# A change to a kernel

A Trainium2 kernel in raw Bass. Each change is traced through the code before it is run; then its result is given, and at the end why.

## The inputs

From the reference program:

~~~python
D_MODEL = 1024
BATCH = 1
SEQ = 256
DEPTH = 1
N_META = 16
BLOCK = 128
D_FF = 2816
EPS = 1e-6
NEG_INF = -1e30
MLA_HEADS = 8
MLA_Q_RANK = 256
MLA_KV_RANK = 128
MLA_NOPE_DIM = 64
MLA_ROPE_DIM = 32
MLA_QK_DIM = MLA_NOPE_DIM + MLA_ROPE_DIM
MLA_V_DIM = 64
ROPE_THETA = 10000.0
FOX_HEADS = 8
FOX_HEAD_DIM = 64
D_MIX = MLA_HEADS * MLA_V_DIM + FOX_HEADS * FOX_HEAD_DIM
IN_SPLITS = (MLA_Q_RANK, MLA_KV_RANK, MLA_ROPE_DIM, 3 * FOX_HEADS * FOX_HEAD_DIM, FOX_HEADS)
D_IN = sum(IN_SPLITS)
HG_HEADS = 8
HG_DK = 128
HG_DV = D_MODEL // HG_HEADS
HG_KW = HG_HEADS * HG_DK
HG_VW = HG_HEADS * HG_DV
HG_CHUNK = 32
CONV_WIDTH = D_MODEL
CONV_K = 31
IN_SIZES = (HG_KW, HG_KW, HG_VW, HG_VW, CONV_WIDTH, CONV_WIDTH, D_MODEL, D_MODEL)
IN_SPLITS_2 = tuple(int(s) for s in np.cumsum(IN_SIZES)[:-1])
N_IN = sum(IN_SIZES)
PEER_HEADS = 8
PEER_NKEYS = 128
PEER_EXPERTS = PEER_NKEYS * PEER_NKEYS
PEER_DQ = 256
PEER_TOPK = 16
PEER_BLOCK = 128
_drawn_inputs = setup_inputs
def setup_inputs(seed=0):
    out = dict(first_inputs(seed))
    for name, value in second_inputs(seed + 1).items():
        if name != "x":
            out[name + "_2"] = value
    return out
def setup_inputs(seed=0):
    import zlib
    import numpy as np
    out = dict(_drawn_inputs(seed))
    spreads = {}
    factors = {'g_ffn1': 5.328,
     'g_mix': 5.182,
     'g_cq': 8.0,
     'g_ckv': 8.0,
     'g_q_mla': 8.0,
     'g_k_mla': 8.0,
     'g_q_fox': 8.0,
     'g_k_fox': 8.0,
     'g_ffn2': 6.301,
     'ada_b_2': 3.912,
     'norm1_g_2': 8.0,
     'hg_norm_g_2': 45.881,
     'conv_b_2': 64.0,
     'conv_ln_g_2': 64.0,
     'conv_ln_b_2': 64.0,
     'norm2_g_2': 59.456,
     'final_g_2': 7.932}
    for name, (base, spread) in spreads.items():
        noise = np.random.default_rng([zlib.crc32(name.encode()), seed]).standard_normal(out[name].shape)
        drawn = base * np.exp(spread * noise) if base else spread * noise
        out[name] = jnp.asarray(drawn.astype(out[name].dtype))
    for name, factor in factors.items():
        out[name] = (out[name] * factor).astype(out[name].dtype)
    return out
~~~

## The kernel

This version passes the check below. Parts that the changes do not touch are left out, as marked.

~~~python
from contextlib import ExitStack
import numpy as np
import concourse.bass as bass
from concourse import mybir
F32 = mybir.dt.float32
F32R = mybir.dt.float32r
U32 = mybir.dt.uint32
ACT = mybir.ActivationFunctionType
ALU = mybir.AluOpType
AX_X = mybir.AxisListType.X
P = 128
D = 1024
KT = D // P
SEQ = 256
N_META = 16
T = N_META + SEQ
X0 = N_META
TT = SEQ // P
D_FF = 2816
FT = D_FF // P
EPS = 1e-6
HEADS = 8
QK = 96
NOPE = 64
ROPE = 32
HD = 64
PE_ROW = 64
FL_ROW = 96
CONV_K = 31
PAD = CONV_K - 1
TOPK = 16
NKEYS = 128
RING = 4
BLOCKS = 16
PIECE = BLOCKS * P
HALF = PIECE // 2
ADA_Q = 4
ADA_W = 6 * D // ADA_Q
WIDE = 64
ARENA_SLOTS = 11
SLOTS = ARENA_SLOTS + 2
HEAD_ROWS = TT * TOPK
ROWS = HEADS * HEAD_ROWS
GROUP = 4
SINGLE = ROWS - 3 * GROUP
GROUPS = [slice(n, n + GROUP) for n in range(0, SINGLE, GROUP)] + [slice(n, n + 1) for n in range(SINGLE, ROWS)]
RING_HEADS = [4, 5]
HALF_HEADS = {1: (4, 0), 3: (4, 1), 5: (5, 0), 7: (5, 1), 9: (6, 0), 11: (6, 1), 13: (7, 0), 15: (7, 1)}
FIRST_HEADS = 4
HEAD_SLOTS = [3, 4, 0, 8]
SLOT_ORDER = [1, 2, 5, 6, 7, 9, 10] + HEAD_SLOTS
GAIN_AFTER = 16
FINAL_STEPS = 5
HALF_D = D // 2
RESIDUAL_FROM = 44
DIAGS = 8
N_BLOCKS = NKEYS * NKEYS // P
W_IN_BLOCKS = 7
ADA_BLOCKS = 1
BEFORE_ADA = 24
FOX_SCALE = HD ** -0.5
MLA_SCALE = QK ** -0.5
NEG = -1e30
FFN_P = FT + FT * KT // BLOCKS
PARTS = [("ffn1", FFN_P), ("w_in", 8), ("w_out", 4), ("ffn2", FFN_P), ("z", 16), ("zi", 4), ("z_gate", 12),
         ("w_b", 4), ("w_a", 4), ("w_out_2", 4), ("wq", 8)]
BASE = {}
_at = 0
for _name, _n in PARTS:
    BASE[_name] = _at
    _at += _n
N_PIECES = _at
VECS = [("g_ffn1", 8), ("g_mix", 8), ("g_ffn2", 8), ("norm1", 8), ("lb0", 8), ("lb1", 8), ("hg_g", 8),
        ("conv_b", 8), ("ln_g", 8), ("ln_b", 8), ("norm2", 8), ("c", 8), ("ada_b", 48), ("g_cq", 2),
        ("g_ckv", 1), ("g_q", 1), ("g_k", 1), ("g_fq", 1), ("g_fk", 1), ("b_f", 1), ("conv_w", 8 * CONV_K)]
COL = {}
_at = 0
for _name, _n in VECS:
    COL[_name] = _at
    _at += _n
N_COLS = _at
CONSTS = [("ident", P), ("mean_d", P), ("mean_256", P), ("mean_128", P), ("mean_64", P), ("mean_96", P),
          ("ones", P), ("rot", P), ("cos", T), ("sin", T), ("neg_mask", P), ("iota", TOPK), ("sel", HEADS)]
CON = {}
_at = 0
for _name, _n in CONSTS:
    CON[_name] = (_at, _n)
    _at += _n
N_CONSTS = _at
LEVELS = [1, 2, 4, 8, 16, 32, 64, P]
def constants():
    c = np.zeros((P, N_CONSTS), np.float32)
    def put(name, a):
        at = CON[name][0]
        c[:a.shape[0], at:at + a.shape[1]] = a
    put("ident", np.eye(P, dtype=np.float32))
    for name, n in (("mean_d", D), ("mean_256", 256), ("mean_128", 128)):
        put(name, np.full((P, P), 1.0 / n, np.float32))
    put("mean_96", np.full((QK, QK), 1.0 / QK, np.float32))
    put("mean_64", np.kron(np.eye(2), np.full((HD, HD), 1.0 / HD)).astype(np.float32))
    put("ones", np.ones((P, P), np.float32))
    half = ROPE // 2
    rot = np.zeros((QK, QK), np.float32)
    for i in range(half):
        rot[NOPE + half + i, NOPE + i] = -1.0
        rot[NOPE + i, NOPE + half + i] = 1.0
    put("rot", rot)
    freq = (1.0 / (np.float32(10000.0) ** (np.arange(half, dtype=np.float32) / np.float32(half)))).astype(np.float32)
    ang = (np.arange(T, dtype=np.float32)[None, :] * freq[:, None]).astype(np.float32).astype(np.float64)
    cos = np.ones((QK, T), np.float32)
    sin = np.zeros((QK, T), np.float32)
    for at in (NOPE, NOPE + half):
        cos[at:at + half] = np.cos(ang)
        sin[at:at + half] = np.sin(ang)
    put("cos", cos)
    put("sin", sin)
    put("neg_mask", np.where(np.arange(P)[None, :] > np.arange(P)[:, None], NEG, 0.0).astype(np.float32))
    sel = np.zeros((P, HEADS), np.float32)
    for h in range(HEADS):
        sel[FL_ROW + h, h] = 1.0 / FOX_SCALE
    put("sel", sel)
    put("iota", np.broadcast_to(np.arange(TOPK, dtype=np.float32), (P, TOPK)))
    masks = np.zeros((P, len(LEVELS) - 1, 2, HD), np.uint32)
    s = np.arange(P)[:, None]
    for n, b in enumerate(LEVELS[:-1]):
        t = np.arange(P).reshape(-1, 2, b)[:, 1].reshape(1, HD)
        masks[:, n] = (s // b == t // b - 1)[:, None, :]
    return c, masks.reshape(P, -1)
def runs(base, n, peel=0):
    at, out = base, []
    while at < base + n:
        left = base + n - at
        if at % RING == 0 and left >= 2 * RING and at - base >= peel:
            out.append((at, left // RING))
            at += left // RING * RING
        else:
            out.append((at, 0))
            at += 1
    return out
def each_piece(eng, base, n, body, peel=0):
    for at, turns in runs(base, n, peel):
        if not turns:
            body(at, at % RING, at // RING)
            continue
        with eng.Fori(0, turns) as i:
            for slot in range(RING):
                body(i * RING + (at + slot), slot, i + at // RING)
def program(nc, a, out):
    ctx = ExitStack()
    with ctx:
        def sb(name, shape, dt=F32):
            return ctx.enter_context(nc.sbuf_tensor(name, shape, dt))
        def sem(name):
            return ctx.enter_context(nc.semaphore(name))
        pairs = nc.dram_tensor("pairs", (NKEYS * NKEYS, 2 * D), F32, kind="Internal").ap()
        ps = ctx.enter_context(nc.psum_tensor("ps", [P, 8, 512], F32))
        ring = sb("ring", [P, RING, PIECE])
        h = sb("h", [P, KT, T])
        u_all = sb("u", [P, KT * T])
        u = u_all[:, :].rearrange("p (k t) -> p k t", t=T)
        cols = sb("cols", [P, N_COLS])
        con = sb("con", [P, N_CONSTS])
        masks = sb("masks", [P, (len(LEVELS) - 1) * P], U32)
        rstd = sb("rstd", [P, T])
        silu_c = sb("silu_c", [P, KT])
        ada = sb("ada", [P, 48])
        lb = sb("lb", [P, 6, KT])
        gain1 = sb("gain1", [P, KT])
        gain2 = sb("gain2", [P, KT])
        eps = sb("eps", [P, 1])
        warm = sb("warm", [P, 1])[:, :]
        ARENA = 34816
        arena_at = -(-nc.sbuf_base // 32) * 32
        arena = sb("arena", [P, ARENA])
        spot = [0]
        def place(at=None):
            if at is not None:
                spot[0] = at
        def view(*shape):
            n = int(np.prod(shape))
            assert spot[0] + n <= ARENA, (spot[0], n)
            v = arena[:, spot[0]:spot[0] + n]
            spot[0] += n
            names = "abcd"[:len(shape)]
            if len(shape) == 1:
                return v
            return v.rearrange(f"p ({' '.join(names)}) -> p {' '.join(names)}",
                               **dict(zip(names, shape)))
        def parts(name, *shape):
            t = nc.alloc_sbuf_tensor_at(name, [P] + list(shape), F32R, offset=arena_at + 4 * spot[0])
            view(*shape)
            return t[:, :, :], t[:, :, :].bitcast(F32)
        def C(name):
            at, n = CON[name]
            return con[:, at:at + n]
        def V(name, k=0, n=1):
            return cols[:, COL[name] + k:COL[name] + k + n]
# ... lines 198 to 266 left out
        AT = view(HEADS, 3, P)
# ... lines 268 to 377 left out
        kn_done = sem("kn_done")
# ... lines 379 to 385 left out
        rope_step = sem("rope_step")
# ... lines 387 to 461 left out
        PROJ_BANKS = 6
        STAT_BANKS = [0, 0, 0, 0, 3]
        HEAD_BANKS = [3, 4, 5, 7]
        FK_BANKS = [2, 0, 1, 2]
        NORM_BANKS = [0, 1, 2, 6]
        GATES = [ACT.Silu, ACT.Sigmoid, ACT.Sigmoid]
        Z_BANKS = [4, 5, 6, 7]
        GATE_BANKS = [4, 5, 6]
        LN_BANK = 7
        LEVEL_BANKS = [2, 0]
        GAPS = [0]
        GAPS.append(BASE["ffn2"] - BASE["w_out"])
        GAPS.append(GAPS[1] + BASE["w_b"] - BASE["z_gate"])
        def half_number(part, piece, e):
            return (piece - GAPS[part]) * 2 + e
        def w_parts(part):
            return (late_hi, late_lo, late_hi_f) if part == 2 else (w_hi, w_lo, w_hi_f)
        def q_scale(hd, t):
            return qscale[:, t * HEADS + hd:t * HEADS + hd + 1] if hd < HEADS else FOX_SCALE
        NORM_COLS = [slice(0, T), slice(0, T), xc, xc, xc]
        Y_BANKS = [0, 2]
        RING_SLOTS = [(BASE["wq"] + hd - FIRST_HEADS) % RING for hd in RING_HEADS]
        SLOT_AT = SLOT_ORDER * 3 + [ARENA_SLOTS] + SLOT_ORDER + [ARENA_SLOTS + 1]
        while len(SLOT_AT) < ROWS:
            SLOT_AT.append(SLOT_AT[-SLOTS])
        TURN = [SLOT_AT[:n].count(SLOT_AT[n]) for n in range(ROWS)]
        def slot_of(n):
            at = SLOT_AT[n]
            return rows[:, at, :] if at < ARENA_SLOTS else ring[:, RING_SLOTS[at - ARENA_SLOTS], :]
        def landing(n):
            return row_in[SLOT_AT[n]], TURN[n] * 16 + 16
        def held_before(n):
            return max(i for i in range(n) if SLOT_AT[i] == SLOT_AT[n])
        def q_bank(hd):
            return 6 if hd >= FIRST_HEADS else hd % 2 * 2
        def q_pieces(hd):
            return 2 * hd + 2 * TT
        def score_pieces(hd):
            return hd + TT
# ... lines 501 to 551 left out
            def first_head(hd):
                sp.dma_start(rows[:, HEAD_SLOTS[hd], :], a["stream"][BASE["wq"] + hd]).then_inc(first_heads_in, 16)
# ... lines 554 to 617 left out
        def _(act):
            act.dma_start(con[:, :], a["con"]).then_inc(con_in, 16)
            act.dma_start(cols[:, :], a["cols"]).then_inc(cols_in, 16)
            def high(k, piece, slot, turn, e):
# ... lines 622 to 628 left out
            def high2(k, piece, slot, turn):
                for e in range(2):
                    high(k, piece + 2, (slot + 2) % RING, turn + (slot + 2) // RING, e)
# ... lines 632 to 636 left out
            def norm(n, between=()):
                c = NORM_COLS[n]
                w = c.stop - c.start
                if n == 0:
                    act.wait_ge(x_in, 16)
                    act.wait_ge(set_up, 1)
                dst = sq if n < 3 else sq2
                act.activation(warm, eps[:, :], ACT.Sqrt)
                for k in range(KT):
                    if n:
                        act.wait_ge(h_done, KT * (n - 1) + k + 1)
                    act.activation(dst[:, k, 0:w], h[:, k, c], ACT.Square).then_inc(sq_done, 1)
                for part in between:
                    part()
                act.wait_ge(ss_done, n + 1)
                act.activation(rstd[:, 0:w], ps[:, STAT_BANKS[n], 0:w], ACT.Sqrt, bias=eps[:, :]).then_inc(sqrt_done, 1)
            def ffn(k):
                base = BASE["ffn2" if k else "ffn1"]
                w = SEQ if k else T
                def body(piece, slot, turn):
                    act.wait_ge(half_used, half_number(k, piece, 1))
                    act.activation(act_g[:, slot, 0:w], ps[:, 2 * slot, 0:w], ACT.Silu).then_inc(silu_done, 1)
                    high2(k, piece, slot, turn)
                each_piece(act, base, FT, body, peel=0 if k else RING)
                each_piece(act, base + FT, FFN_P - FT - 1, lambda *piece: high2(k, *piece))
# ... lines 662 to 778 left out
            def forget_or_query(piece, slot, turn):
                z_copy((piece - BASE["z"]) * 2, ACT.Copy, piece, slot, turn)
            def gate_copy(i):
                act.wait_ge(z_mm, i + 1)
                act.activation(gates[:, i // KT, i % KT, :], ps[:, GATE_BANKS[i % 3], 0:SEQ], GATES[i // KT]).then_inc(z_ev, 1)
# ... lines 784 to 822 left out
            def late(n):
                piece = BASE["w_b"] + n // 2
                high(2, piece, piece % RING, piece // RING, n % 2)
# ... lines 826 to 860 left out
            def tok_copy(n):
                act.wait_ge(tok_mm, n + 1)
                act.activation(hf[:, n // 2, n % 2 * 512:n % 2 * 512 + 512], ps[:, 6 + n % 2, :], ACT.Copy).then_inc(tok_ev, 1)
            def gate_exp(hd):
                act.wait_ge(gate_sub, hd + 1)
                act.activation(own_gate, own_gate, ACT.Exp).then_inc(gate_e, 1)
# ... lines 867 to 871 left out
            def first_scores(t):
                act.wait_ge(sc_mm, t + 1)
                act.activation(own_scores[:, t].rearrange("p e n -> p (e n)"), ps[:, 4, t * SEQ:(t + 1) * SEQ], ACT.Copy
                               ).then_inc(sc_ev, 1)
            def shifted(k):
                act.wait_ge(u_scaled, KT + k + 1)
                act.activation(u[:, k, 0:SEQ], u[:, k, 0:SEQ], ACT.Identity, bias=ada[:, 24 + k:25 + k]).then_inc(u_done, 1)
# ... lines 879 to 883 left out
            def score_copy(hd):
                act.wait_ge(sc_mm, score_pieces(hd))
                act.activation(scores[:, hd].rearrange("p t e n -> p (t e n)"), ps[:, 4 + hd % 2, :], ACT.Copy
                               ).then_inc(sc_ev, 1)
# ... lines 888 to 902 left out
            def mean_root(t):
                act.wait_ge(fin_step, FINAL_STEPS * t + 3)
                act.activation(fin[:, 2 * t + 1:2 * t + 2], fin[:, 2 * t:2 * t + 1], ACT.Sqrt, bias=eps[:, :],
                               scale=1.0 / D).then_inc(fin_act, 1)
# ... lines 907 to 944 left out
        def _(dve):
            steps = {}
            def then(ins, s):
                steps[s.name] = steps.get(s.name, 0) + 1
                ins.then_inc(s, 1)
                dve.wait_ge(s, steps[s.name])
# ... lines 951 to 953 left out
            then(dve.tensor_tensor(lb[:, 2], V("lb1", 0, KT), lb[:, 0], ALU.subtract), lb_step)
            def norm(n, gain, shift=None, split=True):
                c = NORM_COLS[n]
                w = c.stop - c.start
                def u_low(k):
                    dve.wait_ge(u_hi_done, KT * n + k + 1)
                    dve.tensor_tensor(u_lo[:, k, 0:w], u[:, k, 0:w], u_hi_f[:, k, 0:w], ALU.subtract).then_inc(u_lo_done, 1)
                def shifted(k):
                    dve.wait_ge(u_scaled, KT * (n - 3) + k + 1)
                    dve.tensor_scalar(u[:, k, 0:w], u[:, k, 0:w], shift(k), None, ALU.add).then_inc(u_done, 1)
                dve.wait_ge(sqrt_done, n + 1)
                dve.reciprocal(rstd[:, 0:w], rstd[:, 0:w]).then_inc(rstd_done, 1)
                dve.wait_ge(rstd_done, n + 1)
                for k in range(KT):
                    ins = dve.scalar_tensor_tensor(u[:, k, 0:w], h[:, k, c], gain(k), rstd[:, 0:w], ALU.mult, ALU.mult)
                    if shift is None:
                        ins.then_inc(u_done, 1)
                        if k >= 2:
                            u_low(k - 2)
                    else:
                        ins.then_inc(u_scaled, 1)
                        if k:
                            shifted(k - 1)
                        if split and k >= 3:
                            u_low(k - 3)
                if shift is not None:
                    shifted(KT - 1)
                if split:
                    for k in range(KT - 2 if shift is None else KT - 3, KT):
                        u_low(k)
            def low(k, piece, slot):
                half = slot % 2 * 2
                dve.wait_ge(hi_done, half_number(k, piece, 1))
                dve.tensor_tensor(w_lo[:, half, :], ring[:, slot, 0:HALF], w_hi_f[:, half, :], ALU.subtract).then_inc(lo_done, 1)
            def low2(k, piece, slot):
                low(k, piece + 2, (slot + 2) % RING)
# ... lines 990 to 994 left out
            def ffn(k):
                base = BASE["ffn2" if k else "ffn1"]
                w = SEQ if k else T
                def body(piece, slot):
                    f = piece - (base - FT * k)
                    g = act_g[:, slot, 0:w]
                    dve.wait_ge(silu_done, f + 1)
                    dve.wait_ge(half_used, half_number(k, piece, 2))
                    dve.tensor_tensor(g, g, ps[:, 2 * slot + 1, 0:w], ALU.mult).then_inc(glu_made, 1)
                    dve.wait_ge(glu_made, f + 1)
                    dve.tensor_copy(glu_hi[:, bass.ds(piece - base, 1), 0:w].rearrange("p o t -> p (o t)"), g).then_inc(glu_high, 1)
                    dve.wait_ge(glu_high, f + 1)
                    dve.tensor_tensor(glu_lo[:, bass.ds(piece - base, 1), 0:w].rearrange("p o t -> p (o t)"), g,
                                      glu_hi_f[:, bass.ds(piece - base, 1), 0:w].rearrange("p o t -> p (o t)"), ALU.subtract
                                      ).then_inc(glu_done, 1)
                    low2(k, piece, slot)
                if k:
                    each_piece(dve, base, FT, lambda piece, slot, turn: body(piece, slot))
                    for piece in range(base + FT, base + FFN_P - 1):
                        low2(k, piece, piece % RING)
                else:
                    n = FT // (2 * RING)
                    with dve.Fori(0, n) as i:
                        for j in range(2 * RING):
                            body(i * (2 * RING) + j, j % RING)
                            if j % 2:
                                ada_add(i, j // 2)
                    for piece in range(n * 2 * RING, FFN_P):
                        if piece < FT:
                            body(piece, piece % RING)
                        elif piece < FFN_P - 1:
                            low2(k, piece, piece % RING)
                        if piece % 2 and piece < KT * ADA_Q:
                            ada_add(piece // (2 * RING), piece % (2 * RING) // 2)
                c = slice(0, T) if k == 0 else xc
                for m in range(KT):
                    dve.wait_ge(down_done, KT * k + m + 1)
                    dve.scalar_tensor_tensor(h[:, m, c], ps[:, m, 0:w], 0.5, h[:, m, c], ALU.mult, ALU.add
                                             ).then_inc(h_done, 1)
                low2(k, base + FFN_P - 1, (base + FFN_P - 1) % RING)
# ... lines 1035 to 1099 left out
            for hd in range(HEADS):
                dve.wait_ge(kn_mm, hd + 1)
                dve.wait_ge(rope_step, 3 * (4 + hd) + 3)
                dve.tensor_tensor(km[0:QK, hd, :], km[0:QK, hd, :], ps[0:QK, NORM_BANKS[hd % 4], 0:T], ALU.mult
                                  ).then_inc(kn_done, 1)
            dve.wait_ge(f_ln, 1)
# ... lines 1106 to 1154 left out
            TAPS = 2 * (CONV_K - 1)
            tap = [0]
            def unit_made(pair):
                both = slice(2 * pair, 2 * pair + 2)
                dve.wait_ge(z_ev, 4 * (pair + 1))
                dve.tensor_tensor(pad_glu[:, both, PAD:PAD + SEQ], z[:, 0, both], z[:, 1, both], ALU.mult).then_inc(pad_done, 1)
# ... lines 1161 to 1189 left out
            def blocks(x, b, e):
                v = x.rearrange("p h t -> p (h t)").rearrange("p (n e b) -> p n e b", e=2, b=b)
                return v[:, :, e, :]
            def last(x, b, e):
                v = x.rearrange("p h t -> p (h t)").rearrange("p (n e b) -> p n e b", e=2, b=b)
                return v[:, :, e, b - 1:b].broadcast_to([P, KT * SEQ // (2 * b), b])
# ... lines 1196 to 1277 left out
            def tile_made(name, m):
                dve.wait_ge(half_used, half_number(2, BASE[name], m + 1))
# ... lines 1280 to 1288 left out
            def merged_low(m):
                dve.wait_ge(m_hi_done, m + 1)
                dve.tensor_tensor(m_lo[:, m, :], gates[:, 1, m, :], m_hi_f[:, m, :], ALU.subtract).then_inc(m_lo_done, 1)
# ... lines 1292 to 1324 left out
            def step(ins):
                ins.then_inc(tk, 1)
                count[0] += 1
            def passed():
                dve.wait_ge(tk, count[0])
# ... lines 1330 to 1335 left out
            def without(chains, rests):
                for (v, _, src), rest in zip(chains, rests):
                    step(dve.match_replace(rest, v[:, 0:8], src, -3.0e38))
            def of(tiles):
                return slice(tiles[0], tiles[-1] + 1)
            def square(tiles):
                return [P, len(tiles), TOPK, TOPK]
# ... lines 1343 to 1430 left out
            def squared(t):
                then(dve.tensor_tensor_reduce(hf[:, t, :], acc[:, t, :], acc[:, t, :], 1.0, 0.0, ALU.mult, ALU.add,
                                              fin[:, 2 * t:2 * t + 1]), fin_step)
            def scaled(t):
                dve.wait_ge(fin_act, t + 1)
                if t == 0:
                    dve.wait_ge(final_in, 16)
                then(dve.reciprocal(fin[:, 8 + t:9 + t], fin[:, 2 * t + 1:2 * t + 2]), fin_step)
                then(dve.scalar_tensor_tensor(acc[:, t, :], acc[:, t, :], fin[:, 8 + t:9 + t], final_g, ALU.mult, ALU.mult),
                     fin_step)
            for t in range(TT):
                for part in (choose_halves, choose_rest, choose_sums, choose_index):
                    part(0, [t])
            dve.wait_ge(tok_ev, 4)
            parts = (choose_halves, choose_rest, choose_sums, choose_index)
            for g, group in enumerate(GROUPS):
                hd, at = divmod(g, HEAD_ROWS // GROUP)
                for n in range(group.start, group.stop):
                    dot(n)
                    if n == group.start and g and n <= SINGLE:
                        weights(g - 1)
                    if n >= SINGLE:
                        weights(g)
                    if n == ROWS - 11:
                        gained(0)
                    if n == ROWS - 10:
                        added(0)
                    if n == ROWS - 9:
                        squared(0)
                    if n == ROWS - 6:
                        scaled(0)
                if g == 0:
                    gate_made(0)
                if hd < HEADS - 1:
                    if at < len(parts):
                        parts[at](hd + 1)
                    if at == len(parts):
                        gate_made(hd + 1)
            def last_half(half):
                c = slice(half * HALF_D, (half + 1) * HALF_D)
                if half:
                    dve.wait_ge(row_summed, ROWS)
                else:
                    dve.wait_ge(first_half, 1)
                    dve.wait_ge(tok_mm, 4 * TT)
                then(dve.tensor_tensor(acc[:, 1, c], ps[:, Y_BANKS[1] + half, :], y_gain[:, c], ALU.mult), fin_step)
                then(dve.tensor_tensor(acc[:, 1, c], acc[:, 1, c], ps[:, 6 + half, :], ALU.add), fin_step)
            for half in range(2):
                last_half(half)
            for half in range(2):
                c = slice(half * HALF_D, (half + 1) * HALF_D)
                then(dve.tensor_tensor(hf[:, 1, c], acc[:, 1, c], final_g[:, c], ALU.mult), fin_step)
            dve.wait_ge(fin_act, 2)
            then(dve.reciprocal(fin[:, 9:10], fin[:, 7:8]), fin_step)
            dve.wait_ge(end_act, 3)
            dve.tensor_scalar(acc[:, 1, 0:HALF_D], hf[:, 1, 0:HALF_D], fin[:, 9:10], None, ALU.mult).then_inc(half_out, 1)
        @block.tensor
        def _(pe):
            def parts_ready(k, piece, e):
                if e:
                    pe.wait_ge(used, piece + 1)
                else:
                    pe.wait_ge(lo_done, piece + (1 - GAPS[k]))
            def split_tile(dst, k, piece, slot, e, w, ready=None, x=(u_hi, u_lo)):
                half = slot % 2 * 2 + e
                hi, lo, _ = w_parts(k)
                parts_ready(k, piece, e)
                for b in range(KT):
                    if ready:
                        ready(b)
                    block = slice(b * P, (b + 1) * P)
                    pe.matmul(dst, hi[:, half, block], x[0][:, b, 0:w], start=(b == 0), stop=False)
                    pe.matmul(dst, hi[:, half, block], x[1][:, b, 0:w], start=False, stop=False)
                    mm = pe.matmul(dst, lo[:, half, block], x[0][:, b, 0:w], start=False, stop=(b == KT - 1))
                mm.then_inc(half_used, 1)
            def blk(slot, b):
                return ring[:, slot, b * P:(b + 1) * P]
            LAG = 3
            def square_mean(n, k):
                w = NORM_COLS[n].stop - NORM_COLS[n].start
                src = sq if n < 3 else sq2
                pe.wait_ge(sq_done, KT * n + k + 1)
                mm = pe.matmul(ps[:, STAT_BANKS[n], 0:w], C("mean_d"), src[:, k, 0:w], start=(k == 0), stop=(k == KT - 1))
                if k == KT - 1:
                    mm.then_inc(ss_done, 1)
            def norm(n, first=0):
                for k in range(first, KT):
                    square_mean(n, k)
            def ffn(k):
                base = BASE["ffn2" if k else "ffn1"]
                w = SEQ if k else T
                def up(piece, slot, turn):
                    f = piece - (base - FT * k)
                    if not (k == 0 and isinstance(piece, int) and piece < RING):
                        pe.wait_ge(glu_done, f - (RING - 1))
                    first = isinstance(piece, int) and piece == base
                    if k and isinstance(piece, int) and piece == base + 2:
                        pe.wait_ge(ada_done, 1)
                    for e in range(2):
                        split_tile(ps[:, 2 * slot + e, 0:w], k, piece, slot, e, w,
                                   (lambda b: pe.wait_ge(u_lo_done, KT * 2 * k + b + 1)) if first and e == 0 else None)
                each_piece(pe, base, FT, up, peel=0 if k else RING)
                def sums_by_age():
                    for age in range(RING):
                        pe.wait_ge(glu_done, FT * (k + 1) - (RING - 1) + age)
                        slot = (base + FT - RING + age) % RING
                        yield from (2 * slot, 2 * slot + 1)
                def down(piece, slot, turn):
                    f = (piece - (base + FT)) * 2
                    for e in range(2):
                        half = slot % 2 * 2 + e
                        parts_ready(k, piece, e)
                        first = isinstance(f, int) and f + e == 0
                        hi = glu_hi[:, bass.ds(f + e, 1), 0:w].rearrange("p o t -> p (o t)")
                        lo = glu_lo[:, bass.ds(f + e, 1), 0:w].rearrange("p o t -> p (o t)")
                        for m in sums_by_age() if first else range(KT):
                            block = slice(m * P, (m + 1) * P)
                            pe.matmul(ps[:, m, 0:w], w_hi[:, half, block], hi, start=first, stop=False)
                            pe.matmul(ps[:, m, 0:w], w_hi[:, half, block], lo, start=False, stop=False)
                            mm = pe.matmul(ps[:, m, 0:w], w_lo[:, half, block], hi, start=False, stop=False)
                        mm.then_inc(half_used, 1)
                each_piece(pe, base + FT, FFN_P - FT - 1, down, peel=1)
                last = base + FFN_P - 1
                for e in range(2):
                    parts_ready(k, last, e)
                for m in range(KT):
                    block = slice(m * P, (m + 1) * P)
                    for e in range(2):
                        half = last % 2 * 2 + e
                        hi, lo = glu_hi[:, FT - 2 + e, 0:w], glu_lo[:, FT - 2 + e, 0:w]
                        pe.matmul(ps[:, m, 0:w], w_hi[:, half, block], hi, start=False, stop=False)
                        pe.matmul(ps[:, m, 0:w], w_hi[:, half, block], lo, start=False, stop=False)
                        mm = pe.matmul(ps[:, m, 0:w], w_lo[:, half, block], hi, start=False, stop=(e == 1))
                    mm.then_inc(down_done, 1)
                    if m >= LAG:
                        square_mean(2 * k + 1, m - LAG)
                pe.wait_ge(down_done, KT * (k + 1))
                pe.sem_inc(half_used, 1)
                pe.sem_inc(half_used, 1)
            def ada_sums(first, end):
                pe.wait_ge(ada_step, KT * ADA_Q + ADA_Q)
                flat = ada_acc.rearrange("p q w -> p (q w)")
                for m in range(first, end):
                    mm = pe.matmul(ps[:, 1, m:m + WIDE], flat[:, m * P:(m + 1) * P], C("ones")[:, 0:WIDE], start=True, stop=True)
                mm.then_inc(ada_mm, 1)
            def keep_warm(n):
                for i in range(n):
                    pe.matmul(ps[:, 7, 0:SEQ], C("mean_d"), con[:, 0:SEQ], start=True, stop=True)
            pe.wait_ge(con_in, 16)
            norm(0)
            keep_warm(7)
            ffn(0)
            norm(1, KT - LAG)
            keep_warm(9)
            def token_tiles(first, n):
                return [(first + s * P, min(P, T - first - s * P)) for s in range(n)]
            for p in range(6):
                piece = BASE["w_in"] + p
                for e in range(2):
                    i = 2 * p + e
                    if i >= PROJ_BANKS:
                        pe.wait_ge(proj_ev, i - PROJ_BANKS + 1)
                    split_tile(ps[:, i % PROJ_BANKS, 0:T], 0, piece, piece % RING, e, T,
                               (lambda b: pe.wait_ge(u_lo_done, KT + b + 1)) if i == 0 else None)
                if p == 2:
                    pe.wait_ge(proj_ev, 3)
                    for k in range(2):
                        pe.matmul(ps[:, 6, 0:T], C("mean_256"), lat_sq[:, k, :], start=(k == 0), stop=(k == 1))
                    pe.matmul(ps[:, 7, 0:T], C("mean_128"), lat_sq[:, 2, :], start=True, stop=True).then_inc(lat_mm, 1)
            pe.wait_ge(proj_ev, 9)
            for p in range(2):
                piece = BASE["w_in"] + 6 + p
                for e in range(2):
                    half = piece % 2 * 2 + e
                    parts_ready(0, piece, e)
                    for b in range(2):
                        k = p * 4 + e * 2 + b
                        wide = slice(b * 512, (b + 1) * 512)
                        for t, (at, n) in enumerate(token_tiles(0, 3)):
                            pe.matmul(ps[0:n, t, :], u_hi[:, k, at:at + n], w_hi[:, half, wide], start=(k == 0), stop=False)
                            pe.matmul(ps[0:n, t, :], u_lo[:, k, at:at + n], w_hi[:, half, wide], start=False, stop=False)
                            mm = pe.matmul(ps[0:n, t, :], u_hi[:, k, at:at + n], w_lo[:, half, wide], start=False, stop=(k == KT - 1))
                    mm.then_inc(half_used, 1)
            pe.wait_ge(proj_ev, 12)
            pe.wait_ge(lat_sqrt, 2)
            two = C("mean_64").rearrange("p (e d) -> p d e", e=2)[:, 0:WIDE // 2, :]
            for kind, tiles in ((0, token_tiles(X0, 2)), (1, token_tiles(0, 3))):
                for s, (at, n) in enumerate(tiles):
                    for j in range(4):
                        col = 16 * kind + s * 8 + j * 2
                        mm = pe.matmul(ps[0:n, 6, col:col + WIDE].rearrange("p (d e) -> p d e", e=2), sq[:, 4 * kind + j, at:at + n],
                                       two, start=True, stop=True)
            mm.then_inc(fstat_mm, 1)
            pe.wait_ge(small_in, 16 * 3)
            pe.wait_ge(lat_done, 3)
            for b in range(4):
                for i in range(2):
                    hd = 2 * b + i
                    for k in range(2):
                        mm = pe.matmul(ps[0:QK, HEAD_BANKS[b], i * SEQ:(i + 1) * SEQ], wuq[:, k, hd * QK:(hd + 1) * QK],
                                       cqn[:, k, :], start=(k == 0), stop=(k == 1))
                mm.then_inc(q_raw_mm, 1)
            def spread(dst, rms, kind, j, tiles):
                for s, (at, n) in enumerate(tiles):
                    for e in range(2):
                        col = 16 * kind + s * 8 + j * 2 + e
                        mm = pe.matmul(dst[HD * e:HD * e + HD, s * P:s * P + n], rms[0:n, col:col + 1].broadcast_to([n, HD]),
                                       ident[0:n, 0:n], start=True, stop=True)
                return mm
            def fox_query(j):
                mm = spread(ps[:, j // 2, j % 2 * SEQ:j % 2 * SEQ + SEQ], frms, 0, j, token_tiles(X0, 2))
                if j % 2:
                    mm.then_inc(fq_mm, 1)
            def fox_key(j):
                if j:
                    pe.wait_ge(fox_done, (4, 8, 9)[j - 1])
                spread(ps[:, FK_BANKS[j], :], frms, 1, j, token_tiles(0, 3)).then_inc(fk_mm, 1)
            def mla_key(hd):
                if hd < 4:
                    pe.wait_ge(q_raw_ev, hd + 1)
                else:
                    pe.wait_ge(k_raw_ev, hd - 3)
                pe.matmul(ps[0:NOPE, HEAD_BANKS[hd % 4], 0:T], wuk[:, hd * NOPE:(hd + 1) * NOPE], ckvn, start=True, stop=True
                          ).then_inc(k_raw_mm, 1)
            pe.wait_ge(frec, 1)
            pe.wait_ge(fv_ev, 3)
            for j in range(4):
                fox_query(j)
                mla_key(j)
            for j in range(4):
                fox_key(j)
                mla_key(4 + j)
            for b in range(4):
                pe.wait_ge(k_raw_ev, 5 + b)
                pe.matmul(ps[0:QK, HEAD_BANKS[b], :], C("rot")[0:QK, 0:QK],
                          qm[0:QK, 2 * b:2 * b + 2, :].rearrange("p a t -> p (a t)"), start=True, stop=True).then_inc(qrot_mm, 1)
            def key_rotated(hd):
                pe.wait_ge(rope_step, 3 * hd + 1)
                pe.matmul(ps[0:QK, HEAD_BANKS[hd % 4], 0:T], C("rot")[0:QK, 0:QK], km[0:QK, hd, :], start=True, stop=True
                          ).then_inc(krot_mm, 1)
            pe.wait_ge(fstat_sqrt, 2)
            pe.wait_ge(kpe_done, 2)
            one = C("mean_96")[0:QK, 0:WIDE]
            for s, (at, n) in enumerate(token_tiles(0, 2)):
                for hd in range(HEADS):
                    pe.matmul(ps[0:n, 6, s * 8 + hd:s * 8 + hd + WIDE], qsq[0:QK, hd, at:at + n], one, start=True, stop=True)
                key_rotated(s)
            for s, (at, n) in enumerate(token_tiles(0, 3)):
                if s:
                    key_rotated(1 + s)
                for hd in range(HEADS):
                    col = 16 + s * 8 + hd
                    mm = pe.matmul(ps[0:n, 6, col:col + WIDE], ksq[0:QK, hd, at:at + n], one, start=True, stop=True)
            mm.then_inc(mstat_mm, 1)
            def key_norm(hd):
                if hd >= 4:
                    pe.wait_ge(kn_done, hd - 3)
                for s, (at, n) in enumerate(token_tiles(0, 3)):
                    col = 16 + s * 8 + hd
                    mm = pe.matmul(ps[0:QK, NORM_BANKS[hd % 4], at:at + n], mrms[0:n, col:col + 1].broadcast_to([n, QK]),
                                   ident[0:n, 0:n], start=True, stop=True)
                mm.then_inc(kn_mm, 1)
            pe.wait_ge(fox_done, 12)
            for t, (at, n) in enumerate(token_tiles(0, 3)):
                mm = pe.matmul(ps[0:n, t, :], ckvn[:, at:at + n], wuv, start=True, stop=True)
            mm.then_inc(vm_mm, 1)
            for hd in range(4, HEADS):
                key_rotated(hd)
            pe.wait_ge(mrec2, 1)
            pe.wait_ge(vm_ev, 3)
            for hd in range(HEADS):
                key_norm(hd)
            pe.wait_ge(kn_done, HEADS)
            units = 2 * HEADS * TT
            def scores_of(n):
                hd, t = divmod(n, TT)
                keys_n = X0 + P * (t + 1)
                q = slice(t * P, (t + 1) * P)
                dst = ps[:, n % 3, 0:keys_n]
                if n >= 3:
                    pe.wait_ge(exp_done, n - 2)
                if hd < HEADS:
                    pe.matmul(dst, qm[0:QK, hd, q], km[0:QK, hd, 0:keys_n], start=True, stop=False)
                else:
                    f = hd - HEADS
                    if f + t == 0:
                        pe.wait_ge(cum_done, 3)
                    pe.matmul(dst, fqz[:, f, q], fk[:, f // 2, 0:keys_n], start=True, stop=False)
                    pe.matmul(dst, cumz[:, X0 + t * P:X0 + (t + 1) * P], C("sel")[:, f:f + 1].broadcast_to([P, keys_n]), start=False, stop=False)
                    pe.matmul(dst, C("sel")[:, f:f + 1].broadcast_to([P, P]), ncumz[:, 0:keys_n], start=False, stop=False)
                pe.matmul(ps[:, n % 3, keys_n - P:keys_n], ident, C("neg_mask"), start=False, stop=True).then_inc(s_mm, 1)
            def turn_probs(n):
                t = n % TT
                full = t + 1
                bank = 3 + n % 2
                pe.wait_ge(p_done, n + 1)
                if n >= 2:
                    pe.wait_ge(pT_ev, n - 1)
                for s in range(full):
                    pe.transpose(ps[:, bank, s * P:(s + 1) * P], probs[:, n % 4, s * P:(s + 1) * P], ident)
                pe.transpose(ps[0:N_META, bank, full * P:(full + 1) * P],
                             probs[:, n % 4, full * P:full * P + N_META], ident).then_inc(pT_mm, 1)
            def weigh(n):
                hd, t = divmod(n, TT)
                full = t + 1
                v = (vM if hd < HEADS else vF)
                pair = (hd % HEADS) // 2
                c = slice(pair * P, pair * P + P)
                pe.wait_ge(pT_ev, n + 1)
                if n >= 2:
                    pe.wait_ge(o_ev, n - 1)
                for s in range(full):
                    pe.matmul(ps[:, 5 + n % 2, 0:P], v[:, s, c], probsT[:, n % 2, s, :], start=(s == 0), stop=False)
                pe.matmul(ps[:, 5 + n % 2, 0:P], v[0:N_META, full, c], probsT[0:N_META, n % 2, full, :],
                          start=False, stop=True).then_inc(o_mm, 1)
            scores_of(0)
            scores_of(1)
            for n in range(units):
                if n + 2 < units:
                    scores_of(n + 2)
                turn_probs(n)
                if n:
                    weigh(n - 1)
            weigh(units - 1)
            pe.wait_ge(o_ev, units)
            for p in range(4):
                piece = BASE["w_out"] + p
                slot = piece % RING
                pe.wait_ge(landed[slot], piece // RING * 16 + 16)
                for e in range(2):
                    m = 2 * p + e
                    for b in range(KT):
                        mm = pe.matmul(ps[:, m, 0:SEQ], blk(slot, e * KT + b), oT[:, b, 0:SEQ], start=(b == 0), stop=(b == KT - 1))
                    mm.then_inc(wo_mm, 1)
                pe.wait_ge(wo_mm, 2 * p + 2)
                pe.sem_inc(used, 1)
            norm(2)
            ada_sums(0, 24)
            ffn(1)
            norm(3, KT - LAG)
            ada_sums(24, 48)
            def z_piece(piece, slot, turn):
                m = (piece - BASE["z"]) * 2
                for e in range(2):
                    if not isinstance(m, int) or m + e >= 4:
                        pe.wait_ge(z_ev, m + e - 3)
                    first = isinstance(m, int) and m + e == 0
                    split_tile(ps[:, Z_BANKS[slot % 2 * 2 + e], 0:SEQ], 1, piece, slot, e, SEQ,
                               (lambda b: pe.wait_ge(u_lo_done, 3 * KT + b + 1)) if first else None)
            each_piece(pe, BASE["z"], 16, z_piece, peel=2)
            pe.wait_ge(ada_done, 4)
            for p in range(4):
                piece = BASE["zi"] + p
                slot = piece % RING
                for e in range(2):
                    half = slot % 2 * 2 + e
                    parts_ready(1, piece, e)
                    for b in range(2):
                        k = p % 2 * 4 + 2 * e + b
                        block = slice(b * 512, (b + 1) * 512)
                        for t in range(TT):
                            dst = ps[:, t * 2 + p // 2, :]
                            c = slice(t * P, (t + 1) * P)
                            pe.matmul(dst, u_hi[:, k, c], w_hi[:, half, block], start=(k == 0), stop=False)
                            pe.matmul(dst, u_hi[:, k, c], w_lo[:, half, block], start=False, stop=False)
                            mm = pe.matmul(dst, u_lo[:, k, c], w_hi[:, half, block], start=False, stop=(k == KT - 1))
                    mm.then_inc(half_used, 1)
            def gate_piece(p):
                piece = BASE["z_gate"] + p
                slot = piece % RING
                pe.wait_ge(landed[slot], piece // RING * 16 + 16)
                for e in range(2):
                    i = 2 * p + e
                    pe.wait_ge(z_ev, 4 * KT + max(i - 2, 0))
                    for b in range(KT):
                        mm = pe.matmul(ps[:, GATE_BANKS[i % 3], 0:SEQ], blk(slot, e * KT + b), u[:, b, 0:SEQ],
                                       start=(b == 0), stop=(b == KT - 1))
                    mm.then_inc(z_mm, 1)
                pe.wait_ge(z_mm, 2 * p + 2)
                pe.sem_inc(used, 1)
            def level(n):
                pe.wait_ge(lev_in, 2 * n + 1)
                if n >= 2:
                    pe.wait_ge(lev_out, n)
                kk = k_even[:, n % 2] if n else key
                bank = LEVEL_BANKS[n % 2]
                for hd in range(HEADS):
                    if LEVELS[n] < P:
                        for half in range(TT):
                            at = hd * TT + half
                            mm = pe.matmul(ps[:, bank + at // 8, at % 8 * HD:at % 8 * HD + HD], kk[:, hd, half * P:half * P + P],
                                           q_odd[:, n % 2, at * HD:at * HD + HD], start=True, stop=True)
                    else:
                        mm = pe.matmul(ps[:, bank + hd // 4, hd % 4 * P:hd % 4 * P + P], kk[:, hd, 0:P],
                                       q_odd[:, n % 2, hd * P:hd * P + P], start=True, stop=True)
                mm.then_inc(lev_mm, 1)
            gate_piece(0)
            pe.wait_ge(zi_ev, 4)
            pe.wait_ge(qk_done, 1)
            for hd in range(HEADS):
                for t in range(TT):
                    mm = pe.matmul(ps[:, 1, hd * TT + t:hd * TT + t + WIDE], qk[:, hd, t * P:(t + 1) * P], C("ones")[:, 0:WIDE],
                                   start=True, stop=True)
            mm.then_inc(diag_mm, 1)
            pe.wait_ge(f_done, KT + 1)
            level(0)
            gate_piece(1)
            gate_piece(2)
            pe.wait_ge(lev_out, 1)
            for n in range(1, 4):
                level(n)
                gate_piece(1 + 2 * n)
                gate_piece(2 + 2 * n)
            level(4)
            for m in range(KT):
                pe.wait_ge(conv_step, (m // 2 + 1) * (2 * CONV_K) - 1 + m % 2)
                mm = pe.matmul(ps[:, LN_BANK, 0:SEQ], C("mean_d"), z[:, 0, m, :], start=(m == 0), stop=(m == KT - 1))
            mm.then_inc(ln_mm, 1)
            level(5)
            gate_piece(9)
            pe.wait_ge(ln_act, 1)
            for m in range(KT):
                mm = pe.matmul(ps[:, LN_BANK, 0:SEQ], C("mean_d"), sq2[:, m, :], start=(m == 0), stop=(m == KT - 1))
            mm.then_inc(ln_mm, 1)
            level(6)
            gate_piece(10)
            level(7)
            gate_piece(11)
            pe.wait_ge(lev_out, len(LEVELS) + 1)
            for hd in range(HEADS):
                c = slice(hd * P, hd * P + P)
                at = hd % 2 * SEQ
                pe.matmul(ps[:, hd // 2, at:at + P], zi[:, 0, c], AT[:, hd, 0, :], start=True, stop=True)
                pe.matmul(ps[:, hd // 2, at + P:at + 2 * P], zi[:, 0, c], AT[:, hd, 2, :], start=True, stop=False)
                mm = pe.matmul(ps[:, hd // 2, at + P:at + 2 * P], zi[:, 1, c], AT[:, hd, 1, :], start=False, stop=True)
                if hd % 2:
                    mm.then_inc(oh_mm, 1)
            def output_squares():
                pe.wait_ge(oh_ev, 8)
                for t in range(TT):
                    for hd in range(HEADS):
                        mm = pe.matmul(ps[:, 0, t * HEADS + hd:t * HEADS + hd + WIDE], sq2[:, hd, t * P:(t + 1) * P],
                                       C("mean_128")[:, 0:WIDE], start=True, stop=True)
                mm.then_inc(on_mm, 1)
            def last_product(name, first, x, ready=None):
                for m in range(KT):
                    piece = BASE[name] + m // 2
                    if first + m < 4:
                        pe.wait_ge(z_ev, 7 * KT)
                    elif first < 2 * KT or m < 4:
                        pe.wait_ge(dense_ev, first + m - 3)
                    else:
                        pe.wait_ge(h_done, 3 * KT + m - 3)
                    split_tile(ps[:, Z_BANKS[m % 4], 0:SEQ], 2, piece, piece % RING, m % 2, SEQ, x=x,
                               ready=(lambda b: pe.wait_ge(ready, b + 1)) if m == 0 and ready else None)
                    if name == "w_b" and m == 0:
                        output_squares()
                    if name == "w_b" and m == 1:
                        pe.wait_ge(on_rec, 1)
                        for hd in range(HEADS):
                            for t in range(TT):
                                mm = pe.matmul(ps[:, hd // 2, hd % 2 * SEQ + t * P:hd % 2 * SEQ + t * P + P],
                                               o_rms[:, t * HEADS + hd:t * HEADS + hd + 1].broadcast_to([P, P]), ident,
                                               start=True, stop=True)
                            if hd % 2:
                                mm.then_inc(on_mm, 1)
                    if name == "w_out_2" and m >= LAG - 1:
                        square_mean(4, m - (LAG - 1))
            pe.wait_ge(cv_lo_done, 1)
            last_product("w_b", 0, (cv_hi, cv_lo))
            last_product("w_a", KT, (o_hi, o_lo), o_lo_done)
            last_product("w_out_2", 2 * KT, (m_hi, m_lo), m_lo_done)
            norm(4, KT - (LAG - 1))
            pe.wait_ge(keys_in, 16)
            def tok_turn(n):
                t, half = n // 2, n % 2
                if n >= 2:
                    pe.wait_ge(tok_ev, n - 1)
                for i in range(4):
                    mm = pe.transpose(ps[:, 6 + half, i * P:(i + 1) * P], u[:, half * 4 + i, t * P:(t + 1) * P], ident)
                mm.then_inc(tok_mm, 1)
            def residual_turn(n):
                t, half = n // 2, n % 2
                if n == 0:
                    pe.wait_ge(sc_ev, score_pieces(HEADS - 1))
                    pe.wait_ge(tok_ev, 6)
                for i in range(4):
                    mm = pe.transpose(ps[:, 4 + n, i * P:(i + 1) * P], h[:, half * 4 + i, X0 + t * P:X0 + (t + 1) * P], ident)
                mm.then_inc(tok_mm, 1)
            def scores_with(hd, t):
                for e in range(2):
                    mm = pe.matmul(ps[:, 4 + hd % 2, (t * 2 + e) * NKEYS:(t * 2 + e + 1) * NKEYS],
                                   qh[:, hd % 2, e, t * P:(t + 1) * P], keys[:, hd * 2 + e, :], start=True, stop=True)
                return mm
            def head_block(hd, b):
# ... lines 1926 to 1935 left out
            def first_scores(t):
                pe.wait_ge(q_ev, 2 * t + 2)
                scores_with(0, t).then_inc(sc_mm, 1)
# ... lines 1939 to 1957 left out
            def gain_turn():
                pe.wait_ge(q_ev, q_pieces(HEADS - 1))
                for k in range(KT):
                    mm = pe.matmul(ps[:, 6 + k // 4, k % 4 * P:k % 4 * P + P], ada[:, 40 + k:41 + k].broadcast_to([P, P]), ident,
                                   start=True, stop=True)
                mm.then_inc(gain_mm, 1)
            def weigh_rows(g):
# ... lines 1965 to 1999 left out
def _blocks(w):
    k, m = w.shape
    return w.reshape(k // P, P, m // P, P).transpose(0, 2, 1, 3)
def _pieces(blocks):
    n = blocks.shape[0]
    return blocks.reshape(n // BLOCKS, BLOCKS, P, P).transpose(0, 2, 1, 3).reshape(n // BLOCKS, P, PIECE)
def _by_output(w):
    b = _blocks(w)
    return _pieces(b.transpose(1, 0, 2, 3).reshape(-1, P, P))
def _by_input(w):
    return _pieces(_blocks(w).reshape(-1, P, P))
def _wide(w):
    k, m = w.shape
    b = w.reshape(k // P, P, m // 512, 4, P).transpose(2, 0, 3, 1, 4)
    return _pieces(b.reshape(-1, P, P))
def layout(x):
    f = {k: np.asarray(v) for k, v in x.items()}
    def ffn(n):
        g, up, dn = f[f"w{n}_gate"][0], f[f"w{n}_up"][0], f[f"w{n}_down"][0]
        gu = np.stack([_blocks(g).transpose(1, 0, 2, 3), _blocks(up).transpose(1, 0, 2, 3)], 1)
        return np.concatenate([_pieces(gu.reshape(-1, P, P)), _by_input(dn)])
# ... lines 2021 to 2035 left out
    def put(name, v):
        v = v.reshape(-1, P).T
        cols[:, COL[name]:COL[name] + v.shape[1]] = v
# ... lines 2039 to 2051 left out
    wukv = f["w_ukv"][0].reshape(P, HEADS, NOPE + HD)
    con, masks = constants()
    tokens = np.concatenate([f["meta_tokens"], f["x"][0]], 0)
    return {
        "x_t": tokens.T.reshape(KT, P, T).transpose(1, 0, 2),
        "stream": stream, "ada": ada, "cols": cols, "con": con, "masks": masks,
        "wuq": f["w_uq"][0].reshape(2, P, HEADS * QK).transpose(1, 0, 2),
        "wuk": wukv[:, :, :NOPE].reshape(P, HEADS * NOPE),
# ... lines 2060 to 2063 left out
def kernel(**inputs):
# ... lines 2065 to 2068 left out
    args = {k[3:]: nc.dram_tensor(k, v.shape, mybir.dt.from_np(v.dtype), kind="ExternalInput").ap()
            for k, v in arrays.items()}
    out = nc.dram_tensor("out", (1, SEQ, D), F32, kind="ExternalOutput").ap()
# ... lines 2072 to 2075 left out
~~~

## The check

Each version is built for the chip and then run in the instruction-level simulator with its race detector on. The run must end, and the outputs must be finite and agree with the reference within bounds. A version can fail by a data race, a semaphore race, a deadlock, NaN or inf, wrong values, a read of memory that it has not written, or a refusal by the build. The simulator fills memory that was never written with NaN and refuses most reads of bytes that still belong to an earlier tile.

## Change 1, to the kernel above

~~~diff
--- before.py
+++ after.py
@@ -37,6 +37,7 @@
 ADA_Q = 4
 ADA_W = 6 * D // ADA_Q
 WIDE = 64
+KEPT = 224
 ARENA_SLOTS = 11
 SLOTS = ARENA_SLOTS + 2
 HEAD_ROWS = TT * TOPK
@@ -1578,10 +1579,10 @@
                     pe.matmul(ps[:, 7, 0:SEQ], C("mean_d"), con[:, 0:SEQ], start=True, stop=True)
             pe.wait_ge(con_in, 16)
             norm(0)
-            keep_warm(7)
+            keep_warm(9)
             ffn(0)
             norm(1, KT - LAG)
-            keep_warm(9)
+            keep_warm(12)
             def token_tiles(first, n):
                 return [(first + s * P, min(P, T - first - s * P)) for s in range(n)]
             for p in range(6):
@@ -1699,6 +1700,9 @@
             pe.wait_ge(mrec2, 1)
             pe.wait_ge(vm_ev, 3)
             for hd in range(HEADS):
+                if hd == 4:
+                    for i in range(3):
+                        pe.matmul(ps[:, NORM_BANKS[3], T:T + KEPT], C("mean_d"), con[:, 0:KEPT], start=True, stop=True)
                 key_norm(hd)
             pe.wait_ge(kn_done, HEADS)
             units = 2 * HEADS * TT
@@ -1769,6 +1773,7 @@
             ffn(1)
             norm(3, KT - LAG)
             ada_sums(24, 48)
+            keep_warm(5)
             def z_piece(piece, slot, turn):
                 m = (piece - BASE["z"]) * 2
                 for e in range(2):
~~~

### Trace

1. The hunks in order.
 - `KEPT = 224` is a new constant, used once.
 - `keep_warm(7)` becomes `keep_warm(9)` before `ffn(0)`: PE writes `ps[:, 7, 0:256]` and reads `con`.
 - `keep_warm(9)` becomes `keep_warm(12)` after `norm(1, KT - LAG)`: same bank, same operands.
 - In the `key_norm` loop, at `hd == 4`, three matmuls go to `ps[:, NORM_BANKS[3], T:T + KEPT]`, with no wait and no increment.
 - `keep_warm(5)` is added after `ada_sums(24, 48)`, before `z_piece`: bank 7 again.

2. Operands. `C("mean_d")` is 128 columns of `con`, and `con[:, 0:KEPT]` is columns 0 to 223. PE passed `pe.wait_ge(con_in, 16)` before all of them, and `constants()` fills the whole array. Both operands are F32 in SBUF. The target is columns 272 to 495 of a 512-column bank, so the output fits in one bank. Legality and unwritten memory close here.

3. The first two counts. At the start, bank 7 has no earlier printed reader, and `norm(0)` uses bank 0. `ffn(0)` later writes bank 7 from PE at slot 3 with `start=(b == 0)`. These are full-array TensorE writes, which go in program order. Two more trips change nothing.

4. After `norm(1, KT - LAG)`: is DVE still reading `ps[:, 7, 0:w]` of the down product? That read increments `h_done` to 8. ACT squares k=7 only after `act.wait_ge(h_done, KT * (n - 1) + k + 1)`, which is 8 for n=1. PE then waits `sq_done` at 8*1+7+1 = 16. DVE's read of bank 7 is therefore complete before the first warm matmul, for 12 trips as for 9.

5. `keep_warm(5)`: the same chain with n=3. ACT waits `h_done` >= 8*2+8 = 24, the last read of `ffn(1)`, and PE waits `sq_done` >= 32 inside `norm(3, KT - LAG)`. Bank 7 is free. `ada_sums(24, 48)` leaves its result in bank 1, so a reader of it touches another bank. The first z tiles go to `Z_BANKS[...]`; bank 7 is overwritten by `split_tile` with a start, and its readers wait on increments that come after the warm matmuls. The hunk closes.

6. The `key_norm` loop by hand, `NORM_BANKS = [0, 1, 2, 6]`:
 - hd=0: bank 0, `kn_mm` 1. hd=1: bank 1, `kn_mm` 2. hd=2: bank 2, `kn_mm` 3.
 - hd=3: bank 6, columns 0:128, 128:256, 256:272, `kn_mm` 4.
 - At hd=4: three matmuls to bank 6, columns 272:496, all 128 partitions. Only then does `key_norm(4)` reach `pe.wait_ge(kn_done, hd - 3)`, value 1.
 - hd=7: waits `kn_done` >= 4, then writes bank 6 again.

7. Who touches bank 6 meanwhile? DVE, at its hd=3: `dve.wait_ge(kn_mm, hd + 1)` is 4, `dve.wait_ge(rope_step, 3 * (4 + hd) + 3)` is 24, then it reads `ps[0:QK, NORM_BANKS[hd % 4], 0:T]`, bank 6, partitions 0 to 95. The `kn_mm` increment rides on the last matmul of `key_norm(3)`, which comes before the warm ones. It says nothing about their completion.

8. Does another wait order the pair? `rope_step` 24 belongs to rotation work fed by `key_rotated(7)`, issued before the loop. In the other direction, PE would need `kn_done` >= 4 before its warm writes. The nearest earlier wait there is `pe.wait_ge(vm_ev, 3)`, and `kn_done` is not waited on until after them. Neither direction is closed.

9. Do disjoint columns save it? The read covers 0:272 and the write 272:496, so the bytes differ. The Trainium skill's PSUM page states that a TensorE write and a VectorE read in one bank and one 32-partition quadrant at once raise `PSUM_COLLISION`, even at disjoint columns. Quadrants 0 to 2 are shared. The has_written bits that `start=True` clears do no harm, because head 3's groups are finished and head 7 starts anew.

10. Is overlap likely in time? DVE must first do heads 0 to 2, so the warm writes may finish before it reaches head 3. If DVE is late on `rope_step`, they do too. If DVE has kept up with PE, it reads right after `kn_mm` 4, exactly when the warm writes run. No semaphore excludes that. In places the printed code signals once per bank, as in `if j % 2: mm.then_inc(fq_mm, 1)` and `if hd % 2: mm.then_inc(oh_mm, 1)`.

11. Weighing. The warm matmuls add no semaphore increment and no wait, so counts and deadlock are untouched; nothing reads what they write, and by steps 3 to 5 and 9 they disturb no open sum, so numeric results are untouched too. The one open place is bank 6 between PE's warm writes and DVE's head-3 read, a PSUM bank conflict that nothing orders. What remains uncertain is whether a detector demands order at bank level for disjoint columns. The forecast is a data race.

Verdict before the run: it fails with a data race (chance of passing: 23 in 100).

### Result

The version failed with a data race.

~~~text
PsumBankConflict: PSUM bank conflict (core 0): DVE READ(ps) and the earlier PE WRITE(ps) both use PSUM bank 6, partitions 0-31, and nothing orders them: the earlier instruction is PE instruction #2138 and engine DVE is only synchronized with PE instructions through #2135.
Prior Instruction I-9425 :  PE Matmult out=[dt.float32@ps_set+3344:[[4096, 128], [1, 224]]] in=[dt.float32@con_set:[[1720, 128], [1, 224]], dt.float32@con_set+128:[[1720, 128], [1, 128]]] start_tensor_calc=True stop_tensor_calc=True tile_size=(128, 128) tile_position=(0, 0) 
Current Instruction I-4880 : DVE TensorTensor wait:S[rope_step]>=24 out=[dt.float32@arena_set+24272:[[34816, 96], [1, 272]]] in=[dt.float32@arena_set+24272:[[34816, 96], [1, 272]], dt.float32@ps_set+3072:[[4096, 96], [1, 272]]] op=AluOpType.mult  update:S[kn_done]++1
~~~

## Trying a fix

Steps 7 to 10 found it: PE #2138 is the third warm matmul, #2135 the last matmul of `key_norm(3)`, carrying `kn_mm` 4. The warm writes must precede that increment; issuing them at `hd == 3` does so without a new wait.

~~~diff
--- before.py
+++ after.py
@@ -1701,5 +1701,5 @@
             pe.wait_ge(vm_ev, 3)
             for hd in range(HEADS):
-                if hd == 4:
+                if hd == 3:
                     for i in range(3):
                         pe.matmul(ps[:, NORM_BANKS[3], T:T + KEPT], C("mean_d"), con[:, 0:KEPT], start=True, stop=True)
~~~

The three matmuls now precede `key_norm(3)` on PE, so its `kn_mm` 4 covers them before DVE reads bank 6. Earlier bank 6 statistics are likely read before `mrec2`, which already guards `key_norm(3)`; the warm writes add quadrant 3, and that rests on left-out readers. Head 3 starts its own sums, and no count changes. The `keep_warm(5)` hunk could hide a second fault, but its `h_done` and `sq_done` chain holds. Chance of passing: 91 in 100.

The patched version passed the check.

The run confirms that the race at bank 6 is gone, in the simulator only and not on a chip. The patch cures the fault: `kn_mm` 4 is now raised after the three writes. It gives up their place directly before the `kn_done` wait of `key_norm(4)`, and DVE's head-3 read now also waits for them. That `mrec2` covers the earlier bank 6 readers stays a guess at left-out lines. The try says that the warm writes must precede that increment, which is too strict: a PE wait for `kn_done` >= 4 before them would also order the pair. No run tested the three `keep_warm` changes alone.

## Why change 1 failed

The rule comes from the Trainium skill's PSUM page: two engines may not use one bank and quadrant at once, whatever the columns. Before the change, PE wrote bank 6 after `key_norm(3)` first in `key_norm(7)`, behind its wait for `kn_done` >= 4, which protected the read. By that page an overlap on a chip raises `PSUM_COLLISION` and can spoil the read; no chip run is shown.

The trace in hindsight. The forecast was right, and steps 6, 7 and 9 decided it.

Step 8 is false in "`rope_step` 24 belongs to rotation work fed by `key_rotated(7)`". The wait is `3 * (4 + hd) + 3`, which gives 24 for head 3 and 36 for head 7, so 24 goes with key head 3. `key_rotated(7)` itself waits for 22. The `rope` body is left out, so that step leaned on unseen lines. Its finding that neither direction is closed stands, since every `key_rotated` call precedes the loop. Step 1 is also wrong that `KEPT` is used once: the added matmul line uses it twice, in `T:T + KEPT` and in `con[:, 0:KEPT]`. Nothing rests on that count.

The first result settles the doubt of step 11: disjoint columns do not satisfy the checker. The patched version keeps the same columns and passes, so the order against `kn_mm` was what was missing.

To carry over. When filler matmuls are added to a PSUM bank and 32-partition quadrant that another engine reads or writes, check that the semaphore releasing that access is incremented by the last filler matmul, by a matmul issued after it or behind a PE wait or an explicit drain that covers it, or that PE waits for the access first; disjoint columns of the bank do not help.
